# Fox attention sample windows: overlap the next query broadcast and the first key-page product with the current window's softmax, with the last pipelined trip peeled off

A Trainium2 kernel in raw Bass, reviewed for correctness before it was run.

## The reference

~~~python
import math
import jax, jax.numpy as jnp
from jax import lax
import numpy as np
D_MODEL = 1024
BATCH = 1
SEQ = 256
DEPTH = 2
DEC_BATCH = 8
DEC_SEQ = 1
PAST_LEN = 1024
PAGE_SIZE = 128
N_A_LAYERS = DEPTH // 2
N_B_LAYERS = DEPTH - N_A_LAYERS
RET_HEADS = D_MODEL // 256
RET_DK = D_MODEL // RET_HEADS
RET_DV = 2 * RET_DK
RET_CHUNK = 128
ROPE_BASE = 10000.0
FOX_HEADS = D_MODEL // 64
FOX_HD = 64
Q_BLOCK = 128
N_GROUPS = 4
EXPERTS_PER_GROUP = 8
N_EXPERTS = N_GROUPS * EXPERTS_PER_GROUP
TOP_K_INNER = 2
D_EXPERT = D_MODEL // 4
EPS = 1e-6
NEG_INF = -1e30
kernel_name = 'yoco_retnet_fox_hmoe_step'
def rmsnorm(x, g):
    xf = x.astype(jnp.float32)
    y = xf * lax.rsqrt(jnp.mean(xf * xf, axis=-1, keepdims=True) + EPS)
    return (y * g.astype(jnp.float32)).astype(x.dtype)
def adaln(c, w, b, n):
    m = jax.nn.silu(c) @ w + b
    return jnp.split(m[:, None, :], n, axis=-1)
def modulate(h, shift, scale):
    return h * (1.0 + scale) + shift
def rotary(x, pos):
    half = x.shape[-1] // 2
    inv = ROPE_BASE ** (-jnp.arange(half, dtype=jnp.float32) / half)
    ang = pos.astype(jnp.float32)[:, None] * inv[None, :]
    cos = jnp.cos(ang)[None, :, None, :]
    sin = jnp.sin(ang)[None, :, None, :]
    x1, x2 = x[..., :half], x[..., half:]
    return jnp.concatenate([x1 * cos - x2 * sin, x1 * sin + x2 * cos], axis=-1)
def retention_log_gamma():
    return jnp.log(1.0 - 2.0 ** (-5.0 - jnp.arange(RET_HEADS, dtype=jnp.float32)))
def retention_chunk(S, q, k, v, log_gamma):
    L = q.shape[1]
    t = jnp.arange(L, dtype=jnp.float32)
    rel = t[:, None] - t[None, :]
    decay = jnp.where(rel >= 0, jnp.exp(log_gamma[:, None, None] * jnp.maximum(rel, 0.0)), 0.0)
    a = jnp.einsum('bihd,bjhd->bhij', q, k) * decay[None]
    inner = jnp.einsum('bhij,bjhv->bihv', a, v)
    q_dec = jnp.exp((t[:, None] + 1.0) * log_gamma[None, :])
    cross = jnp.einsum('bihd,bhdv->bihv', q * q_dec[None, :, :, None], S)
    k_dec = jnp.exp((L - 1.0 - t)[:, None] * log_gamma[None, :])
    S_new = jnp.exp(L * log_gamma)[None, :, None, None] * S + jnp.einsum('bjhd,bjhv->bhdv', k * k_dec[None, :, :, None], v)
    return inner + cross, S_new
def retention_mixer(h, pos, S0, w_in, w_out):
    B, L, _ = h.shape
    qd = RET_HEADS * RET_DK
    vd = RET_HEADS * RET_DV
    proj = h @ w_in
    q, k, v, g = jnp.split(proj, [qd, 2 * qd, 2 * qd + vd], axis=-1)
    q = rotary(q.reshape(B, L, RET_HEADS, RET_DK).astype(jnp.float32), pos)
    k = rotary(k.reshape(B, L, RET_HEADS, RET_DK).astype(jnp.float32), pos) * (RET_DK ** -0.5)
    v = v.reshape(B, L, RET_HEADS, RET_DV).astype(jnp.float32)
    lg = retention_log_gamma()
    if S0 is None:
        S0 = jnp.zeros((B, RET_HEADS, RET_DK, RET_DV), jnp.float32)
    else:
        S0 = S0.astype(jnp.float32)
    if L > RET_CHUNK and L % RET_CHUNK == 0:
        nc = L // RET_CHUNK
        def to_chunks(t):
            return jnp.moveaxis(t.reshape(B, nc, RET_CHUNK, *t.shape[2:]), 1, 0)
        def step(S, qkv):
            o, S = retention_chunk(S, qkv[0], qkv[1], qkv[2], lg)
            return S, o
        S, o = lax.scan(step, S0, (to_chunks(q), to_chunks(k), to_chunks(v)))
        o = jnp.moveaxis(o, 0, 1).reshape(B, L, RET_HEADS, RET_DV)
    else:
        o, S = retention_chunk(S0, q, k, v, lg)
    o = o * lax.rsqrt(jnp.mean(o * o, axis=-1, keepdims=True) + EPS)
    o = o.reshape(B, L, vd).astype(h.dtype) * jax.nn.silu(g)
    return o @ w_out, S
def fox_block(q, k, v, Fq, Fk, q_pos, k_pos):
    s = jnp.einsum('bqhd,bkhd->bhqk', q, k).astype(jnp.float32) * (FOX_HD ** -0.5)
    s = s + jnp.swapaxes(Fq, 1, 2)[..., :, None] - jnp.swapaxes(Fk, 1, 2)[..., None, :]
    s = jnp.where((k_pos[None, :] <= q_pos[:, None])[None, None], s, NEG_INF)
    p = jax.nn.softmax(s, axis=-1)
    return jnp.einsum('bhqk,bkhd->bqhd', p.astype(v.dtype), v)
def fox_attention(q, k, v, Fq, Fk, q_pos, k_pos):
    B, Lq = q.shape[0], q.shape[1]
    if Lq > Q_BLOCK and Lq % Q_BLOCK == 0:
        nb = Lq // Q_BLOCK
        qb = jnp.moveaxis(q.reshape(B, nb, Q_BLOCK, *q.shape[2:]), 1, 0)
        Fqb = jnp.moveaxis(Fq.reshape(B, nb, Q_BLOCK, Fq.shape[-1]), 1, 0)
        pb = q_pos.reshape(nb, Q_BLOCK)
        out = lax.map(lambda a: fox_block(a[0], k, v, a[1], Fk, a[2], k_pos), (qb, Fqb, pb))
        return jnp.moveaxis(out, 0, 1).reshape(q.shape)
    return fox_block(q, k, v, Fq, Fk, q_pos, k_pos)
def fox_mixer(h, shared, pos, w_q, w_o):
    k_all, v_all, F = shared
    B, L, _ = h.shape
    Lk = k_all.shape[1]
    q = (h @ w_q).reshape(B, L, FOX_HEADS, FOX_HD)
    o = fox_attention(q, k_all, v_all, F[:, Lk - L:], F, pos, jnp.arange(Lk))
    return o.reshape(B, L, FOX_HEADS * FOX_HD) @ w_o
def build_shared_kv(x, c, past, p):
    B, L, _ = x.shape
    sh, sc = adaln(c, p['w_kvmod'], p['b_kvmod'], 2)
    n = modulate(rmsnorm(x, p['g_kv']), sh, sc)
    k, v = jnp.split(n @ p['w_kv'], 2, axis=-1)
    k = k.reshape(B, L, FOX_HEADS, FOX_HD)
    v = v.reshape(B, L, FOX_HEADS, FOX_HD)
    logf = jax.nn.log_sigmoid((n @ p['w_f']).astype(jnp.float32) + p['b_f'].astype(jnp.float32))
    if past is None:
        k_all, v_all, lf_all = k, v, logf
    else:
        k_all = jnp.concatenate([past[0].astype(k.dtype), k], axis=1)
        v_all = jnp.concatenate([past[1].astype(v.dtype), v], axis=1)
        lf_all = jnp.concatenate([past[2].astype(jnp.float32), logf], axis=1)
    F = jnp.cumsum(lf_all, axis=1)
    return (k, v, logf), (k_all, v_all, F)
def hier_moe(h, w_rg, w_re, w_gate, w_up, w_down):
    B, L, _ = h.shape
    lg = (h @ w_rg).astype(jnp.float32)
    pg = jax.nn.softmax(lg, axis=-1)
    _, gi = lax.top_k(lg, 1)
    g_onehot = jax.nn.one_hot(gi[..., 0], N_GROUPS, dtype=jnp.float32)
    p_group = jnp.sum(pg * g_onehot, axis=-1, keepdims=True)
    le = (h @ w_re).astype(jnp.float32).reshape(B, L, N_GROUPS, EXPERTS_PER_GROUP)
    le_sel = jnp.einsum('blge,blg->ble', le, g_onehot)
    tv, ti = lax.top_k(le_sel, TOP_K_INNER)
    w_sel = jax.nn.softmax(tv, axis=-1) * p_group
    ids = gi * EXPERTS_PER_GROUP + ti
    gates = jnp.einsum('blk,blke->ble', w_sel, jax.nn.one_hot(ids, N_EXPERTS, dtype=jnp.float32))
    a = jax.nn.silu(h @ w_gate) * (h @ w_up)
    a = (a.reshape(B, L, N_EXPERTS, D_EXPERT) * gates[..., None].astype(a.dtype)).reshape(B, L, N_EXPERTS * D_EXPERT)
    return a @ w_down
def trunk(x, c, ret_state, past, p):
    B, L, _ = x.shape
    P = 0 if past is None else past[0].shape[1]
    pos = P + jnp.arange(L)
    new_ret = []
    kv_rows = None
    shared = None
    for l in range(DEPTH):
        sh1, sc1, g1, sh2, sc2, g2 = adaln(c, p['w_mod'][l], p['b_mod'][l], 6)
        if l < N_A_LAYERS:
            h = modulate(rmsnorm(x, p['g_mix'][l]), sh1, sc1)
            s0 = None if ret_state is None else ret_state[l]
            o, s_new = retention_mixer(h, pos, s0, p['w_ret_in'][l], p['w_ret_out'][l])
            new_ret.append(s_new)
        else:
            if l == N_A_LAYERS:
                kv_rows, shared = build_shared_kv(x, c, past, p)
            h = modulate(rmsnorm(x, p['g_mix'][l]), sh1, sc1)
            o = fox_mixer(h, shared, pos, p['w_fq'][l - N_A_LAYERS], p['w_fo'][l - N_A_LAYERS])
        x = x + g1 * o
        h = modulate(rmsnorm(x, p['g_ffn'][l]), sh2, sc2)
        x = x + g2 * hier_moe(h, p['w_rg'][l], p['w_re'][l], p['w_e_gate'][l], p['w_e_up'][l], p['w_e_down'][l])
    y = rmsnorm(x, p['g_final'])
    return y, jnp.stack(new_ret, axis=0), kv_rows
def setup_inputs(seed: int = 0) -> dict:
    key = jax.random.key(seed)
    ks = jax.random.split(key, 32)
    D = D_MODEL
    n_pages = PAST_LEN // PAGE_SIZE
    n_used = DEC_BATCH * n_pages
    n_pool = (n_used * 5) // 4
    qd = RET_HEADS * RET_DK
    vd = RET_HEADS * RET_DV
    fd = FOX_HEADS * FOX_HD
    ef = N_EXPERTS * D_EXPERT
    nrm = jax.random.normal
    page_table = jax.random.permutation(ks[9], n_pool)[:n_used].reshape(DEC_BATCH, n_pages).astype(jnp.int32)
    return {
        'x_prompt': nrm(ks[0], (BATCH, SEQ, D), jnp.float32),
        'x_sample': nrm(ks[1], (DEC_BATCH, DEC_SEQ, D), jnp.float32),
        'c_prompt': nrm(ks[2], (BATCH, D), jnp.float32),
        'c_sample': nrm(ks[3], (DEC_BATCH, D), jnp.float32),
        'state_ret': nrm(ks[4], (N_A_LAYERS, DEC_BATCH, RET_HEADS, RET_DK, RET_DV), jnp.float32) * (RET_DK ** -0.5),
        'cache_k': nrm(ks[5], (n_pool, PAGE_SIZE, FOX_HEADS, FOX_HD), jnp.float32),
        'cache_v': nrm(ks[6], (n_pool, PAGE_SIZE, FOX_HEADS, FOX_HD), jnp.float32),
        'cache_logf': jax.nn.log_sigmoid(2.5 + nrm(ks[7], (n_pool, PAGE_SIZE, FOX_HEADS), jnp.float32)),
        'page_table': page_table,
        'w_mod': nrm(ks[10], (DEPTH, D, 6 * D), jnp.float32) * D ** -0.5,
        'b_mod': 0.01 * nrm(ks[11], (DEPTH, 6 * D), jnp.float32),
        'g_mix': 1.0 + 0.01 * nrm(ks[12], (DEPTH, D), jnp.float32),
        'g_ffn': 1.0 + 0.01 * nrm(ks[13], (DEPTH, D), jnp.float32),
        'w_ret_in': nrm(ks[14], (N_A_LAYERS, D, 2 * qd + 2 * vd), jnp.float32) * D ** -0.5,
        'w_ret_out': nrm(ks[15], (N_A_LAYERS, vd, D), jnp.float32) * vd ** -0.5,
        'g_kv': 1.0 + 0.01 * nrm(ks[16], (D,), jnp.float32),
        'w_kvmod': nrm(ks[17], (D, 2 * D), jnp.float32) * D ** -0.5,
        'b_kvmod': 0.01 * nrm(ks[18], (2 * D,), jnp.float32),
        'w_kv': nrm(ks[19], (D, 2 * fd), jnp.float32) * D ** -0.5,
        'w_f': nrm(ks[20], (D, FOX_HEADS), jnp.float32) * D ** -0.5,
        'b_f': jax.random.uniform(ks[21], (FOX_HEADS,), jnp.float32, 1.0, 4.0),
        'w_fq': nrm(ks[22], (N_B_LAYERS, D, fd), jnp.float32) * D ** -0.5,
        'w_fo': nrm(ks[23], (N_B_LAYERS, fd, D), jnp.float32) * fd ** -0.5,
        'w_rg': nrm(ks[24], (DEPTH, D, N_GROUPS), jnp.float32) * D ** -0.5,
        'w_re': nrm(ks[25], (DEPTH, D, N_EXPERTS), jnp.float32) * D ** -0.5,
        'w_e_gate': nrm(ks[26], (DEPTH, D, ef), jnp.float32) * D ** -0.5,
        'w_e_up': nrm(ks[27], (DEPTH, D, ef), jnp.float32) * D ** -0.5,
        'w_e_down': nrm(ks[28], (DEPTH, ef, D), jnp.float32) * D_EXPERT ** -0.5,
        'g_final': 1.0 + 0.01 * nrm(ks[29], (D,), jnp.float32),
    }
def reference(x_prompt, x_sample, c_prompt, c_sample, state_ret, cache_k, cache_v, cache_logf, page_table,
              w_mod, b_mod, g_mix, g_ffn, w_ret_in, w_ret_out, g_kv, w_kvmod, b_kvmod, w_kv, w_f, b_f,
              w_fq, w_fo, w_rg, w_re, w_e_gate, w_e_up, w_e_down, g_final):
    p = dict(w_mod=w_mod, b_mod=b_mod, g_mix=g_mix, g_ffn=g_ffn, w_ret_in=w_ret_in, w_ret_out=w_ret_out,
             g_kv=g_kv, w_kvmod=w_kvmod, b_kvmod=b_kvmod, w_kv=w_kv, w_f=w_f, b_f=b_f, w_fq=w_fq, w_fo=w_fo,
             w_rg=w_rg, w_re=w_re, w_e_gate=w_e_gate, w_e_up=w_e_up, w_e_down=w_e_down, g_final=g_final)
    y_prompt, state_ret_prompt, kv_p = trunk(x_prompt, c_prompt, None, None, p)
    nb, n_pages = page_table.shape
    past_len = n_pages * PAGE_SIZE
    past_k = cache_k[page_table].reshape(nb, past_len, FOX_HEADS, FOX_HD)
    past_v = cache_v[page_table].reshape(nb, past_len, FOX_HEADS, FOX_HD)
    past_lf = cache_logf[page_table].reshape(nb, past_len, FOX_HEADS)
    y_sample, state_ret_sample, kv_s = trunk(x_sample, c_sample, state_ret, (past_k, past_v, past_lf), p)
    k_prompt, v_prompt, logf_prompt = kv_p
    k_sample, v_sample, logf_sample = kv_s
    return (y_prompt, y_sample, state_ret_prompt, state_ret_sample, k_prompt, v_prompt, logf_prompt, k_sample, v_sample, logf_sample)
_drawn_inputs = setup_inputs
def setup_inputs(seed=0):
    import zlib
    import numpy as np
    out = dict(_drawn_inputs(seed))
    spreads = {}
    factors = {'g_kv': 4.602, 'b_kvmod': 3.46, 'g_final': 5.776}
    for name, (base, spread) in spreads.items():
        noise = np.random.default_rng([zlib.crc32(name.encode()), seed]).standard_normal(out[name].shape)
        drawn = base * np.exp(spread * noise) if base else spread * noise
        out[name] = __import__('jax').numpy.asarray(drawn.astype(out[name].dtype))
    for name, factor in factors.items():
        out[name] = (out[name] * factor).astype(out[name].dtype)
    return out
~~~

## The kernel before

This version passed the check below.

Parts that the change does not touch are left out, as marked.

~~~python
from contextlib import ExitStack
import numpy as np
import concourse.bass as bass
from concourse import mybir
F32 = mybir.dt.float32
I32 = mybir.dt.int32
ALU = mybir.AluOpType
ACT = mybir.ActivationFunctionType
AX = mybir.AxisListType.X
ds = bass.ds
P = 128
D = 1024
KT = D // P
TP, NS = 256, 8
T = TP + NS
NC = 1 + NS
RH, RK, RV = 4, 256, 512
RVT = RH * RV // P
FH, HD = 16, 64
PAST, PAGE = 1024, 128
NPG = PAST // PAGE
NPAGES = NS * NPG
NG, EG = 4, 8
NE = NG * EG
FF = D // 4
EPS = 1e-6
NEG = -1e30
R = 6
SW = 2048
PICKS = 2 * T
WIN = 128
XW = PICKS // (WIN + 1)
NW = NE + XW
PC = -(-PICKS // P)
PROWS = [min(P, PICKS - c * P) for c in range(PC)]
TROWS = [min(P, T - c * P) for c in range(3)]
S_MOD0, S_RET, S_RO, S_MOE0 = 0, 24, 72, 88
S_KV = S_MOE0 + 3 * NE
S_FQ = S_KV + 8
S_FO = S_FQ + 4
S_MOE1 = S_FO + 4
SLOTS = S_MOE1 + 3 * NE
GAMMA = [1.0 - 2.0 ** (-5.0 - h) for h in range(RH)]
CONST = {}
# ... lines 45 to 51 left out
N_CONST = _at
GU_SLOT = [6 * (e // 2) + 2 * (e % 2) for e in range(NE)]
DN_SLOT = [6 * (e // 2) + 4 + e % 2 for e in range(NE)]
GU_LAST, DN_LAST = GU_SLOT[-1], DN_SLOT[-1]
V_BMOD, V_BKV, V_GAIN, V_BF = 0, 96, 112, 160
N_VEC = 161
G_MIX0, G_MIX1, G_FFN0, G_FFN1, G_KV, G_FINAL = range(6)
SH1, SC1, GT1, SH2, SC2, GT2 = range(6)
class Turns:
    def __init__(self):
        self.count = [0] * 8
        self.at = {}
    def add(self, key, bank):
        self.at[key] = (bank, self.count[bank], 0)
        self.count[bank] += 1
    def loop(self, steps, jobs):
        first = list(self.count)
        per = [sum(b == bank for _, b in jobs) for bank in range(8)]
        for key, bank in jobs:
            self.at[key] = (bank, self.count[bank], per[bank])
            self.count[bank] += 1
        self.count = [f + steps * n for f, n in zip(first, per)]
L = [0, 1, 2, 3]
X0, X1, X2, M = 4, 5, 6, 7
def plan_turns():
    t = Turns()
    t.loop(24 // R, [(("row0", r), (X1, X2)[r % 2]) for r in range(R)] + [("mod0", M)])
    t.add(("rms", 0), X0)
    t.add("mod1", M)
    for i in range(8):
        for m in range(2):
            t.add(("qk", i, m), L[(2 * i + m) % 4])
    for i in range(8):
        for c in range(2):
            t.add(("v", i, c), L[(2 * i + c) % 4])
        t.add(("vs", i), (X0, X1)[i % 2])
    t.add(("past", 0), X0)
    t.add(("past", 1), X1)
    t.add("past_total", X0)
    for i in range(16):
        t.add(("row1", i), X2)
    for h in range(RH):
        t.add(("ra", h), X0)
        t.add(("rk", h), X1)
        for v in range(4):
            t.add(("ro", h, v), L[v])
        for s in range(2):
            t.add(("rs", h, s), X2)
    for i in range(8):
        for u in range(4):
            t.add(("vb", 4 * i + u), X0)
        for m in range(2):
            t.add(("g", i, m), L[(2 * i + m) % 4])
        t.add(("row1", 16 + i), X2)
    for h in range(RH):
        t.add(("os", h), X1)
        t.add(("osT", h), X1)
    for h in range(RH):
        t.add(("gn", h), L[h])
# ... lines 111 to 116 left out
    def moe(l):
        t.add(("rms", 1 + 2 * l), X0)
        t.add(("logits", l), X1)
        t.add(("logitsT", l), X1)
        t.add(("count", l), X2)
        for c in range(3):
            for i in range(2):
                t.add(("ht", l, c, i), L[(2 * c + i) % 4])
        t.add(("place", l), X0)
        for k in range(KT):
            for i in range(2):
                t.add(("sorted", l, k, i), (2 * k + i) % 8)
        t.loop(NE // 2, [(("GU", l, 0), L[0]), (("GU", l, 1), L[1]), (("aT", l, 0), L[2]), (("aT", l, 1), L[3])] +
               [(("Y", l, e, i), (X0, X1, X2, M)[2 * e + i]) for e in range(2) for i in range(2)])
        for c in range(PC):
            t.add(("gT", l, c), L[c % 4])
        for k in range(KT):
            t.add(("sum", l, k), k)
    moe(0)
    t.add(("rms", 2), X0)
    t.add("flogit", X1)
    t.add("logfT", X2)
    t.add("F", X0)
    for i in range(4):
        for m in range(2):
            t.add(("fk", i, m), L[(2 * i + m) % 4])
    for i in range(4):
        for c in range(2):
            t.add(("fv", i, c), L[(2 * i + c) % 4])
        t.add(("fvs", i), (X0, X1)[i % 2])
    for i in range(4):
        for m in range(2):
            t.add(("fq", i, m), L[(2 * i + m) % 4])
    t.add("own_score", X1)
    t.add("own_F", X2)
    t.add("fvsT", X0)
    t.add(("qrow", 0), X1)
    t.add(("qrow", 1), X2)
    t.add(("qb", 0, "pre"), X0)
    t.add(("qb", 1, "pre"), X1)
    def window(tag):
        values = [(("pv", 0, tag), X2), (("pv", 1, tag), M)]
        heads = [(("ps", 0, tag), L[0]), (("ps", 1, tag), L[1]), (("pT", 0, tag), L[2]), (("pT", 1, tag), L[3]),
                 (("po", 0, tag), L[0]), (("po", 1, tag), L[1])]
        scores = [(("mxT", tag), X0), (("mxb", tag), X1), (("qb", 0, tag), X0), (("qb", 1, tag), X1),
                  (("den", tag), X0)]
        turned = [(("oT", tag), X1)]
        return {"first": heads + scores, "mid": values + heads + scores + turned, "last": values + turned}[tag]
    for key, bank in window("first"):
        t.add(key, bank)
    t.loop(NS - 1, window("mid"))
    for key, bank in window("last"):
        t.add(key, bank)
    for n in range(4):
        for m in range(2):
            t.add(("fout", n, m), L[(2 * n + m) % 4])
    moe(1)
    t.add(("rms", 4), X0)
    return t.at
class Steps:
    def __init__(self, eng, sem):
        self.eng, self.sem, self.n, self.offset = eng, sem, 0, None
    def step(self, ins):
        ins.then_inc(self.sem, 1)
        self.n += 1
    def wait(self):
        self.eng.wait_ge(self.sem, self.n if self.offset is None else self.offset + self.n)
    def enter(self, it, per):
        self.offset, self.per, self.start = it * per, per, self.n
    def leave(self, steps):
        assert self.n - self.start == self.per, (self.n - self.start, self.per)
        self.n += self.per * (steps - 1)
        self.offset = None
def build(nc, consts, x_in, c_in, vecs, wsmall, wstream, kcache, vcache, lfcache, ptable, state,
# ... lines 191 to 193 left out
    with ctx:
        def sb(name, shape, dt=F32):
            return ctx.enter_context(nc.sbuf_tensor(name, shape, dt))
        def sem(name):
            return ctx.enter_context(nc.semaphore(name))
        y_rows = nc.dram_tensor("y_rows", (PICKS + WIN, D), F32, kind="Internal").ap()
# ... lines 200 to 221 left out
        class Region:
            def __init__(self, start):
                self.at = start
            def take(self, *shape, rows=P):
# ... lines 226 to 231 left out
                if len(shape) == 3:
                    a = a.rearrange("p (a b c) -> p a b c", a=shape[0], b=shape[1])
                return a
        ret = Region(0)
        qk = ret.take(2 * KT, T)
# ... lines 237 to 337 left out
        bank = [ctx.enter_context(nc.psum_tensor(f"bank{i}", [P, 512], F32)) for i in range(8)]
# ... lines 339 to 432 left out
        def _(sp):
# ... lines 434 to 441 left out
            def stream(lo, hi):
# ... lines 443 to 448 left out
                for n in range(lo + laps * R, hi):
                    sp.wait_ge(slot_used, n - R + 1)
                    sp.dma_start(ring[:, n % R, :], wstream[n]).then_inc(slot_in[n % R], 16)
            def key_page(b, j, first=False):
                page = sp.value_load(page_ids[0:1, ds(b * NPG + j, 1)], min_val=0, max_val=kcache.shape[0] - 1)
                if not first:
                    sp.wait_ge(k_used, b * NPG + (j - 3))
                sp.dma_start(kpg[:, j % 4, :], kcache[ds(page, 1)].rearrange("a p n -> p (a n)")) \
                    .then_inc(k_in[j % 4], 16)
# ... lines 458 to 465 left out
            for j in range(4, NPG):
                key_page(0, j)
            with sp.Fori(0, NS - 1) as it:
                for j in range(NPG):
                    key_page(it + 1, j)
            stream(S_MOE1 + 1, SLOTS)
        @block.gpsimd
        def _(pool):
            pool.dma_start(page_ids[:], ptable).then_inc(ids_in, 16)
            pool.wait_ge(ids_in, 16)
            with pool.Fori(0, NPAGES) as j:
                page = pool.value_load(page_ids[0:1, ds(j, 1)], min_val=0, max_val=kcache.shape[0] - 1)
                pool.dma_start(past_lf.rearrange("p b g h -> p (b g) h")[:, ds(j, 1), :].rearrange("p a h -> p (a h)"),
                               lfcache[ds(page, 1)].rearrange("a p h -> p (a h)")).then_inc(lf_in, 16)
            def state_of(u):
                return u % NS * RH + u // NS
            for u in range(4):
                pool.dma_start(st[:, u, :, :], state[state_of(u)]).then_inc(state_in[u], 16)
# ... lines 484 to 495 left out
            def page_of(j):
                return pool.value_load(page_ids[0:1, ds(j, 1)], min_val=0, max_val=kcache.shape[0] - 1)
            def load_page(ring_, cache, sems, r, page):
                pool.dma_start(ring_[:, r, :], cache[ds(page, 1)].rearrange("a p n -> p (a n)")).then_inc(sems[r], 16)
# ... lines 500 to 505 left out
            def store_windows(l):
                pool.wait_ge(windows_ready, l + 1)
                with pool.Fori(0, NE // 2) as it:
                    first = [pool.value_load(start_ids[0:1, ds(it * 2 + e, 1)], min_val=0, max_val=PICKS)
                             for e in range(2)]
                    for e in range(2):
                        moved(pool, ("Y", l, e, 0), it)
                        moved(pool, ("Y", l, e, 1), it)
                        pool.wait_ge(y_stored[1 - e], it * 16 + 16 * (l * (NE // 2) + e))
                        pool.dma_start(y_rows[ds(first[e], WIN)], y_sb[:, e, :]).then_inc(y_stored[e], 16)
                for e in range(2):
                    pool.wait_ge(y_stored[e], 16 * (l + 1) * (NE // 2))
                with pool.If(further(pool, l) > 0):
                    with pool.Fori(0, XW) as i:
                        gu = pool.value_load(extra_ids[0:1, ds(i, 1)], min_val=0, max_val=GU_LAST)
                        down = pool.value_load(extra_ids[0:1, ds(i + XW, 1)], min_val=0, max_val=DN_LAST)
# ... lines 522 to 531 left out
                        pool.dma_start(y_rows[ds(to, WIN)], y_sb[:, 0, :]).then_inc(far_stored[l], 16)
                        pool.wait_ge(far_stored[l], i * 16 + 16)
                pool.wait_ge(xw_ready, (l + 1) * (NE + 2))
                for c, rows in enumerate(PROWS):
                    pool.dma_start(y_sorted[0:rows, c, :], y_rows[c * P:c * P + rows]).then_inc(y_in[c], 16)
            store_windows(0)
            def values_of(b, j, tag=None, it=None):
                page = page_of(b * NPG + j)
                if j >= 4:
                    pool.wait_ge(v_used, b * (NPG - 1) + (j - 3))
                elif j < 3:
                    pool.wait_ge(v_used, b * (NPG - 1) + (j + 5 - (NPG - 1)))
                else:
                    result(pool, ("pv", 1, tag), it)
                load_page(vpg, vcache, v_in, j % 4, page)
            with pool.Fori(0, NS - 1) as it:
                b = it + 1
                for j in range(NPG):
                    if j < 4:
                        values_of(it, 4 + j)
                    else:
                        values_of(b, j - 4, "mid", it)
            for j in range(4, NPG):
                values_of(NS - 1, j)
            store_windows(1)
            for r in range(4):
                pool.wait_ge(state_out[r], 16 * NS * RH // 4)
        @block.tensor
        def _(pe):
            first_of_slot = [False]
            def mm(out, w, rhs, start, stop, done=None):
                ins = nc.tensor.matmul(out, w, rhs, start=start, stop=stop, skip_group_check=True)
                if first_of_slot[0]:
                    ins.then_inc(slot_used, 1)
                    first_of_slot[0] = False
                elif done is not None:
                    ins.then_inc(done, 1)
            def turned(out, rows, n, waits, done=None):
                if waits:
                    ins = nc.tensor.matmul(out, rows, ident[0:n, 0:n], start=True, stop=True)
# ... lines 572 to 581 left out
            def begin(key, it=None):
                b, n = turn(key, it)
                if it is not None or n > 0:
                    pe.wait_ge(drained[b], n)
                return bank[b], filled[b]
            def rms(r):
                ps, full = begin(("rms", r))
# ... lines 589 to 597 left out
            def mod_rows(key, n, it=None, blocks=range(KT)):
                w = slot(n)
                b, _ = turn(key, it)
                ps, full = begin(key, it) if blocks[0] == 0 else (bank[b], filled[b])
                for k in blocks:
                    mm(ps[0:NC, 0:256], cs[:, k, :], w[:, k, :], k == 0, k == KT - 1,
                       full if k == KT - 1 else None)
            def mod_turn(key, buf, ps, tile, done=None, it=None):
                moved(pe, key, it)
                for m in range(2):
                    turned(ps[:, (tile + m) * NC:(tile + m + 1) * NC], mrow[0:NC, buf, m * P:(m + 1) * P], NC,
                           m == 0, done if m else None)
            pe.wait_ge(cond_ready, 1)
# ... lines 611 to 622 left out
            mod0_lap(0)
            with pe.Fori(1, 24 // R) as it:
                mod0_lap(it)
            rms(0)
# ... lines 627 to 633 left out
            def mod1_turn(i):
                mod_turn(("row1", i), i % 2, mod1_ps, 2 * i, mod1_full if i == 23 else None)
            def values(key, skey, n, src, i):
                w = slot(n)
                for c in range(2):
# ... lines 639 to 902 left out
            for i in range(4):
                take_slot(S_KV + 4 + i)
                if i == 0:
# ... lines 906 to 909 left out
                    nc.tensor.matmul(ps[0:FH, P:TP], lf_tok[:, 1, :], c_("upto")[:, 0:P], start=False, stop=True,
                                     skip_group_check=True).then_inc(full, 1)
                values("fv", "fvs", S_KV + 4 + i, n2, i)
            pe.wait_ge(h_ready, 4)
            for i in range(4):
# ... lines 915 to 932 left out
            for i in range(2):
# ... lines 934 to 936 left out
                ins.then_inc(full, 1)
            def query_everywhere(tag, b, it=None):
                pe.wait_ge(one_ready, b + 1)
                for i in range(2):
                    ps, full = begin(("qb", i, tag), it)
                    mm(ps[:], ones[0:NS, :], q_one[:, i * 512:(i + 1) * 512], True, True, full)
            query_everywhere("pre", 0)
            def window(tag, b, it=None):
                def value_page(j):
                    if tag == "first":
                        return
                    if j == 0:
                        pe.wait_ge(pd_ready, b)
# ... lines 950 to 952 left out
                    for i in range(2):
                        bk = at[("pv", i, tag)][0]
                        mm(bank[bk][0:FH, :], pD[:, j * FH:(j + 1) * FH], vpg[:, j % 4, i * 512:(i + 1) * 512],
                           j == 0, j == NPG - 1, filled[bk] if j == NPG - 1 else v_used if i else None)
                def head_scores(hh):
                    if tag == "last":
                        return
                    pe.wait_ge(staged, b * 3 + 3)
                    pe.wait_ge(negF_ready, b + 1)
# ... lines 962 to 968 left out
                def head_turn(hh):
                    if tag == "last":
                        return
                    ps, full = begin(("pT", hh, tag), it)
                    pe.wait_ge(p_ready, b * 2 + (hh + 1))
# ... lines 974 to 976 left out
                def head_values(hh):
                    if tag == "last":
                        return
                    moved(pe, ("pT", hh, tag), it)
                    ps, full = begin(("po", hh, tag), it)
                    rows = slice(64 * hh, 64 * hh + 64)
                    mm(ps[rows, 0:TP], v_st[:, 0, rows], pT_sb[:, hh, 0:TP], True, False)
                    mm(ps[rows, P:TP], v_st[:, 1, rows], pT_sb[:, hh, TP:3 * P], False, True, full)
                value_page(0)
                head_scores(0)
                value_page(1)
                head_scores(1)
                value_page(2)
                value_page(3)
                head_turn(0)
                value_page(4)
                head_turn(1)
                head_values(0)
                value_page(5)
                head_values(1)
                value_page(6)
                value_page(7)
                if tag != "last":
                    ps, full = begin(("mxT", tag), it)
                    pe.wait_ge(mxp_ready, b + 1)
                    nc.tensor.transpose(ps[0:FH, 0:P], mxp, ident).then_inc(full, 1)
                    pe.wait_ge(mxd_ready, b + 1)
                    ps, full = begin(("mxb", tag), it)
                    mm(ps[:, 0:FH], ones[0:FH, :], mxd, True, True, full)
                    query_everywhere(tag, b + 1, it)
                    pe.wait_ge(psm_ready, b + 1)
                    ps, full = begin(("den", tag), it)
                    mm(ps[:, 0:FH], ones, psm, True, True, full)
                if tag != "first":
                    moved(pe, ("pv", 0, tag), it)
                    moved(pe, ("pv", 1, tag), it)
                    ps, full = begin(("oT", tag), it)
                    for t in range(KT):
                        turned(ps[:, t * FH:(t + 1) * FH], o_row[:, t * P:(t + 1) * P], FH, t == 0,
                               full if t == KT - 1 else None)
            window("first", 0)
            with pe.Fori(0, NS - 1) as it:
                window("mid", it + 1, it)
            window("last", NS)
            pe.wait_ge(sample_done, NS)
            for hh in range(2):
                moved(pe, ("po", hh, "mid"), NS - 2)
            for n in range(4):
                take_slot(S_FO + n)
                for m in range(2):
                    columns(("fout", n, m), S_FO + n, m, fo)
            moe(1, S_MOE1)
            rms(4)
        @block.scalar
        def _(act):
            def copy(out, in_, scale=None):
                if scale is None:
                    return nc.scalar.activation(out, in_, ACT.Copy)
                return nc.scalar.activation(out, in_, ACT.Copy, scale=scale)
            act.wait_ge(cond_in, 16)
            nc.scalar.activation(cs[:], cs[:], ACT.Silu).then_inc(cond_ready, 1)
            act.wait_ge(consts_in, 48)
            eps = c_("eps")
            def mod_rows(key, buf, it=None):
                ps = result(act, key, it)
                copy(mrow[0:NC, buf, :], ps[0:NC, 0:256]).then_inc(free(key), 1)
            with act.Fori(0, 24 // R) as it:
                for r in range(R):
                    mod_rows(("row0", r), r % 2, it)
# ... lines 1046 to 1098 left out
            def moe(l):
# ... lines 1100 to 1119 left out
                def window_turned(e, it):
                    ps = result(act, ("aT", l, e), it)
                    copy(aff_T[:, e, :, :], ps[:, 0:2 * P].rearrange("p (m n) -> p m n", m=2)) \
                        .then_inc(free(("aT", l, e)), 1)
                with act.Fori(0, NE // 2) as it:
                    for e in range(2):
                        ps = result(act, ("GU", l, e), it)
# ... lines 1127 to 1131 left out
                    half_out(1, it)
                with act.If(further(act, l) > 0):
                    with act.Fori(0, XW) as i:
                        act.wait_ge(far_product[l], i * 3 + 1)
                        nc.scalar.activation(act_g[:, 0, :], bank[0][:, 0:FF], ACT.Silu).then_inc(far_silu[l], 1)
                for s, rows in enumerate(PROWS):
                    ps = result(act, ("gT", l, s))
# ... lines 1139 to 1169 left out
            moved(act, ("fq", 3, 1))
            def query_everywhere(tag, it=None):
                for i in range(2):
                    ps = result(act, ("qb", i, tag), it)
                    copy(qb[:, i * 512:(i + 1) * 512], ps[:]).then_inc(free(("qb", i, tag)), 1)
            query_everywhere("pre")
            def window(tag, b, it=None):
                if tag != "last":
                    copy(q_st, fq[:, ds(b, 1), 0:TP].rearrange("p a n -> p (a n)")).then_inc(staged, 1)
                    copy(k_st, fk[:, ds(b, 1), 0:TP].rearrange("p a n -> p (a n)")).then_inc(staged, 1)
                    copy(v_st, fv[:, :, ds(b * P, P)]).then_inc(staged, 1)
                    for hh in range(2):
                        act.wait_ge(neg_max, b * 2 + (hh + 1))
                        nc.scalar.activation(p_sb[:, hh, 0:P], s_sb[:, hh, 0:P], ACT.Exp, bias=hneg[:, hh, 0:1],
                                             accum_out=hsum[:, hh, 0:1])
                        nc.scalar.activation(p_sb[:, hh, P:3 * P], s_sb[:, hh, P:3 * P], ACT.Exp,
                                             bias=hneg[:, hh, 1:2], accum_out=hsum[:, hh, 1:2]).then_inc(p_raw, 1)
                    for hh in range(2):
                        ps = result(act, ("pT", hh, tag), it)
                        copy(pT_sb[:, hh, :], ps[:, 0:3 * P]).then_inc(free(("pT", hh, tag)), 1)
                    for hh in range(2):
                        rows = slice(64 * hh, 64 * hh + 64)
                        ps = result(act, ("po", hh, tag), it)
                        copy(fo[rows, ds(b, 1), 0:TP].rearrange("p a n -> p (a n)"), ps[rows, 0:TP]) \
                            .then_inc(free(("po", hh, tag)), 1)
                if tag != "last":
                    act.wait_ge(shifted, b + 1)
                    nc.scalar.activation(pE, sF, ACT.Exp)
                    nc.scalar.activation(pO, sO, ACT.Exp).then_inc(pE_ready, 1)
                    query_everywhere(tag, it)
                if tag != "first":
                    for i in range(2):
                        ps = result(act, ("pv", i, tag), it)
                        copy(o_row[:, i * 512:(i + 1) * 512], ps[0:FH, :]).then_inc(free(("pv", i, tag)), 1)
                if tag != "last":
                    act.wait_ge(pE_ready, b + 1)
                    copy(pD, pE).then_inc(pd_ready, 1)
            window("first", 0)
            with act.Fori(0, NS - 1) as it:
                window("mid", it + 1, it)
            window("last", NS)
            moe(1)
            rms(4)
            act.wait_ge(h_ready, 6)
            act.dma_start(y_out, h[:]).then_inc(stored, 16)
            act.wait_ge(stored, 16 * 3)
            act.wait_ge(lf_stored, 16)
        @block.vector
        def _(dve):
            own_steps = Steps(dve, dve_steps)
            step, wait = own_steps.step, own_steps.wait
            tt, stt, tsc = nc.vector.tensor_tensor, nc.vector.scalar_tensor_tensor, nc.vector.tensor_scalar
            dve.wait_ge(consts_in, 48)
            def add_bias(key, out, tiles, v0):
                ps = result(dve, key)
                tt(out, ps[:, 0:tiles * NC].rearrange("p (t c) -> p t c", c=NC),
                   bc(vec[:, v0:v0 + tiles].unsqueeze(2), [P, tiles, NC]), ALU.add).then_inc(free(key), 1)
            with dve.Fori(0, 24 // R) as it:
                ps = result(dve, "mod0", it)
                tiles = 2 * R
# ... lines 1230 to 1335 left out
            add_bias("kvmod", kvmod[:], 16, V_BKV)
            def first_max(v, most, is_max, weight, first, best):
                n = v.shape[2]
                step(nc.vector.tensor_reduce(best[0], v, AX, ALU.max))
# ... lines 1340 to 1348 left out
            def moe(l):
# ... lines 1350 to 1470 left out
                with dve.If(further(dve, l) > 0):
                    dve.wait_ge(y_stored[0], 16 * (l + 1) * (NE // 2))
                    with dve.Fori(0, XW) as i:
                        start = start_of(ds(i + NE, 1))
                        nc.vector.tensor_copy(xw[:, 0, :, :], x_sorted[:, :, ds(start, WIN)]).then_inc(far_moved[l], 1)
                        dve.wait_ge(far_product[l], i * 3 + 1)
                        dve.wait_ge(far_silu[l], i + 1)
                        tt(aff[:, 0, :], bank[0][:, FF:2 * FF], act_g[:, 0, :], ALU.mult).then_inc(far_moved[l], 1)
                        dve.wait_ge(far_product[l], i * 3 + 2)
                        nc.vector.tensor_copy(aff_T[:, 0, :, :], bank[2][:, 0:2 * P].rearrange("p (m n) -> p m n", m=2)) \
                            .then_inc(far_moved[l], 1)
                        dve.wait_ge(far_product[l], i * 3 + 3)
                        dve.wait_ge(far_stored[l], i * 16)
                        for n in range(2):
                            ins = nc.vector.tensor_copy(y_sb[:, 0, n * 512:(n + 1) * 512], bank[4 + n][:])
                        ins.then_inc(far_moved[l], 1)
                gate = mod[l][:, 8 * GT2:8 * GT2 + 8, :]
# ... lines 1488 to 1538 left out
            dve.wait_ge(vs_stored, 16)
            def one_query(b):
                tsc(q_one, q_row, ident[0:NS, ds(b, 1)], None, ALU.mult).then_inc(one_ready, 1)
            one_query(0)
            moved(dve, ("qb", 0, "pre"))
            moved(dve, ("qb", 1, "pre"))
            half = [slice(64 * r, 64 * r + 64) for r in range(2)]
            def by_half(a, r):
                return a[half[r]].rearrange("p (t r) -> p r t", r=2)[:, r, :]
            def window(tag, b, it=None):
                if tag != "first":
                    dve.wait_ge(pd_ready, b)
                    wait()
                    step(nc.vector.tensor_copy(pO1, pO))
                    wait()
                    step(nc.vector.tensor_copy(dinv1, dinv))
                if tag != "last":
                    for hh in range(2):
                        ins = tsc(negF[:, hh, :], Fsb, c_("negeye", FH)[:, ds(b * 2 + hh, 1)], None, ALU.mult)
                    ins.then_inc(negF_ready, 1)
                def multiply(j):
                    dve.wait_ge(k_in[j % 4], b * 32 + 16 * (j // 4 + 1))
                    tt(prod[:, j % 2, :], kpg[:, j % 4, :], qb, ALU.mult).then_inc(k_used, 1)
                def add_up(j):
                    dve.wait_ge(k_used, b * NPG + (j + 1))
                    step(nc.vector.tensor_reduce(sc[:, j * FH:(j + 1) * FH],
                                                 prod[:, j % 2, :].rearrange("p (h d) -> p h d", h=FH), AX, ALU.add))
                def head_max(hh):
                    ps = result(dve, ("ps", hh, tag), it)
                    tt(s_sb[:, hh, :], ps[:, 0:3 * P], c_("causal"), ALU.add).then_inc(free(("ps", hh, tag)), 1)
                    moved(dve, ("ps", hh, tag), it)
                    nc.vector.tensor_reduce(hmax[:, hh, 0:1], s_sb[:, hh, 0:P], AX, ALU.max)
                    step(nc.vector.tensor_reduce(hmax[:, hh, 1:2], s_sb[:, hh, P:3 * P], AX, ALU.max))
                    wait()
                    tsc(hneg[:, hh, :], hmax[:, hh, :], -1.0, None, ALU.mult).then_inc(neg_max, 1)
                def norm_p(hh):
                    dve.wait_ge(p_raw, b * 2 + (hh + 1))
                    step(nc.vector.reciprocal(hinv[:, hh, :], hsum[:, hh, :]))
                    wait()
                    tsc(p_sb[:, hh, 0:P], p_sb[:, hh, 0:P], hinv[:, hh, 0:1], None, ALU.mult)
                    tsc(p_sb[:, hh, P:3 * P], p_sb[:, hh, P:3 * P], hinv[:, hh, 1:2], None, ALU.mult) \
                        .then_inc(p_ready, 1)
                if tag != "last":
                    multiply(0)
                    for j in range(1, NPG + 1):
                        if j < NPG:
                            if j > 1:
                                wait()
                            multiply(j)
                        add_up(j - 1)
                        if j in (2, 3):
                            head_max(j - 2)
                        if j in (4, 5):
                            norm_p(j - 4)
                    one_query(b + 1)
                    wait()
                    step(tt(sF, sc, past_F[:, ds(b, 1), :].rearrange("p a c -> p (a c)"), ALU.subtract))
                    wait()
                    nc.vector.tensor_reduce(mxp, sF.rearrange("p (g h) -> p h g", g=NPG), AX, ALU.max) \
                        .then_inc(mxp_ready, 1)
                    ps = result(dve, ("mxT", tag), it)
                    nc.vector.tensor_reduce(mx1, ps[0:FH, 0:P], AX, ALU.max).then_inc(free(("mxT", tag)), 1)
                    moved(dve, ("mxT", tag), it)
                    tsc(mxd, ident[0:FH, 0:FH], mx1, None, ALU.mult).then_inc(mxd_ready, 1)
                    ps = result(dve, ("mxb", tag), it)
                    own_b = s_own[:, ds(b, 1), :].rearrange("p a h -> p (a h)")
                    tt(mx, ps[:, 0:FH], own_b, ALU.max).then_inc(free(("mxb", tag)), 1)
                    moved(dve, ("mxb", tag), it)
                    tt(sF.rearrange("p (g h) -> p g h", g=NPG), sF.rearrange("p (g h) -> p g h", g=NPG),
                       bc(mx.unsqueeze(1), [P, NPG, FH]), ALU.subtract)
                    tt(sO, own_b, mx, ALU.subtract).then_inc(shifted, 1)
                    dve.wait_ge(pE_ready, b + 1)
                    nc.vector.tensor_reduce(psm, pE.rearrange("p (g h) -> p h g", g=NPG), AX, ALU.add) \
                        .then_inc(psm_ready, 1)
                    ps = result(dve, ("den", tag), it)
                    tt(den, ps[:, 0:FH], pO, ALU.add).then_inc(free(("den", tag)), 1)
                    moved(dve, ("den", tag), it)
                    step(nc.vector.reciprocal(dinv, den))
                if tag != "first":
                    for r in range(2):
                        step(tt(oO[half[r]], by_half(pO1, r),
                                fvs[half[r], :, ds(b - 1, 1)].rearrange("p t a -> p (t a)"), ALU.mult))
                    ps = result(dve, ("oT", tag), it)
                    wait()
                    for r in range(2):
                        ins = tt(oS[half[r]], ps[half[r], r:r + (FH + 2) * (KT - 1) + 1:FH + 2], oO[half[r]], ALU.add)
                    ins.then_inc(free(("oT", tag)), 1)
                    moved(dve, ("oT", tag), it)
                    for r in range(2):
                        ins = tt(fo[half[r], :, ds(b + (TP - 1), 1)].rearrange("p t a -> p (t a)"), oS[half[r]],
                                 by_half(dinv1, r), ALU.mult)
                    ins.then_inc(sample_done, 1)
            window("first", 0)
            with dve.Fori(0, NS - 1) as it:
                own_steps.enter(it, 18)
                window("mid", it + 1, it)
                own_steps.leave(NS - 1)
            window("last", NS)
            residual("fout", mod[1][:, 8 * GT1:8 * GT1 + 8, :])
            moe(1)
            normalise(4)
            wait()
            tt(h[:], xn[:], bc(gain[G_FINAL].unsqueeze(2), [P, KT, T]), ALU.mult).then_inc(h_ready, 1)
def constants():
    c = np.zeros((P, N_CONST), np.float32)
    def put(name, value):
        a, n = CONST[name]
        c[:, a:a + n] = value
    i = np.arange(P)
    put("ident", np.eye(P))
    put("ones", 1.0)
    put("half0", (i < 64)[:, None])
# ... lines 1651 to 1676 left out
    put("back", np.concatenate([gu, gu, dn, dn]))
    return c
def features(a):
    return np.ascontiguousarray(a.reshape(a.shape[0], -1, P).transpose(2, 1, 0))
def column_slots(w):
    return w.reshape(KT, P, -1, 256).transpose(2, 1, 0, 3).reshape(-1, P, SW)
def weight_stream(w_mod, w_kvmod, w_ret_in, w_ret_out, w_kv, w_fq, w_fo, w_gate, w_up, w_down):
    s = np.empty((SLOTS, P, SW), np.float32)
# ... lines 1685 to 1692 left out
    for l, base in ((0, S_MOE0), (1, S_MOE1)):
# ... lines 1694 to 1696 left out
        m[:, 4:6] = w_down[l].reshape(NE // 2, 2, 2, P, D).transpose(0, 1, 3, 2, 4).reshape(NE // 2, 2, P, SW)
    return s
def kernel(x_prompt, x_sample, c_prompt, c_sample, state_ret, cache_k, cache_v, cache_logf, page_table,
           w_mod, b_mod, g_mix, g_ffn, w_ret_in, w_ret_out, g_kv, w_kvmod, b_kvmod, w_kv, w_f, b_f,
           w_fq, w_fo, w_rg, w_re, w_e_gate, w_e_up, w_e_down, g_final):
    import concourse.bacc as bacc
    from concourse.bass_utils import run_bass_kernel_spmd
    a = {k: np.asarray(v) for k, v in locals().items() if k not in ("bacc", "run_bass_kernel_spmd")}
# ... lines 1705 to 1735 left out
    for name, v in ins.items():
        v = np.ascontiguousarray(v)
        arrays[name] = v
        args.append(nc.dram_tensor(name, v.shape, mybir.dt.from_np(v.dtype), kind="ExternalInput").ap())
    for name, shape in outs.items():
        args.append(nc.dram_tensor(name, shape, F32, kind="ExternalOutput").ap())
# ... lines 1742 to 1752 left out
~~~

## The change

The change shortens the serial part of each sample window. The broadcast of the next sample's query moves to banks L[2] and L[3], starts before the max and denominator exchange, and is copied into `qb` as soon as the current key products are done. VectorE then does page 0 of the next sample while it waits for TensorE and ScalarE. An `"end"` window is peeled from the loop because its successor has no key pages.

~~~diff
--- before.py
+++ after.py
@@ -156,17 +156,17 @@
     t.add(("qb", 1, "pre"), X1)
     def window(tag):
         values = [(("pv", 0, tag), X2), (("pv", 1, tag), M)]
         heads = [(("ps", 0, tag), L[0]), (("ps", 1, tag), L[1]), (("pT", 0, tag), L[2]), (("pT", 1, tag), L[3]),
-                 (("po", 0, tag), L[0]), (("po", 1, tag), L[1])]
-        scores = [(("mxT", tag), X0), (("mxb", tag), X1), (("qb", 0, tag), X0), (("qb", 1, tag), X1),
-                  (("den", tag), X0)]
+                  (("po", 0, tag), L[0]), (("po", 1, tag), L[1]), (("qb", 0, tag), L[2]), (("qb", 1, tag), L[3])]
+        scores = [(("mxT", tag), X0), (("mxb", tag), X1), (("den", tag), X0)]
         turned = [(("oT", tag), X1)]
-        return {"first": heads + scores, "mid": values + heads + scores + turned, "last": values + turned}[tag]
+        return {"first": heads + scores, "mid": values + heads + scores + turned,
+                "end": values + heads + scores + turned, "last": values + turned}[tag]
     for key, bank in window("first"):
         t.add(key, bank)
-    t.loop(NS - 1, window("mid"))
-    for key, bank in window("last"):
+    t.loop(NS - 2, window("mid"))
+    for key, bank in window("end") + window("last"):
         t.add(key, bank)
     for n in range(4):
         for m in range(2):
             t.add(("fout", n, m), L[(2 * n + m) % 4])
@@ -543,15 +543,17 @@
                     pool.wait_ge(v_used, b * (NPG - 1) + (j + 5 - (NPG - 1)))
                 else:
                     result(pool, ("pv", 1, tag), it)
                 load_page(vpg, vcache, v_in, j % 4, page)
-            with pool.Fori(0, NS - 1) as it:
-                b = it + 1
+            def next_values(tag, b, it=None):
                 for j in range(NPG):
                     if j < 4:
-                        values_of(it, 4 + j)
+                        values_of(b - 1, 4 + j)
                     else:
-                        values_of(b, j - 4, "mid", it)
+                        values_of(b, j - 4, tag, it)
+            with pool.Fori(0, NS - 2) as it:
+                next_values("mid", it + 1, it)
+            next_values("end", NS - 1)
             for j in range(4, NPG):
                 values_of(NS - 1, j)
             store_windows(1)
             for r in range(4):
@@ -996,15 +998,15 @@
                 head_values(1)
                 value_page(6)
                 value_page(7)
                 if tag != "last":
+                    query_everywhere(tag, b + 1, it)
                     ps, full = begin(("mxT", tag), it)
                     pe.wait_ge(mxp_ready, b + 1)
                     nc.tensor.transpose(ps[0:FH, 0:P], mxp, ident).then_inc(full, 1)
                     pe.wait_ge(mxd_ready, b + 1)
                     ps, full = begin(("mxb", tag), it)
                     mm(ps[:, 0:FH], ones[0:FH, :], mxd, True, True, full)
-                    query_everywhere(tag, b + 1, it)
                     pe.wait_ge(psm_ready, b + 1)
                     ps, full = begin(("den", tag), it)
                     mm(ps[:, 0:FH], ones, psm, True, True, full)
                 if tag != "first":
@@ -1014,14 +1016,15 @@
                     for t in range(KT):
                         turned(ps[:, t * FH:(t + 1) * FH], o_row[:, t * P:(t + 1) * P], FH, t == 0,
                                full if t == KT - 1 else None)
             window("first", 0)
-            with pe.Fori(0, NS - 1) as it:
+            with pe.Fori(0, NS - 2) as it:
                 window("mid", it + 1, it)
+            window("end", NS - 1)
             window("last", NS)
             pe.wait_ge(sample_done, NS)
             for hh in range(2):
-                moved(pe, ("po", hh, "mid"), NS - 2)
+                moved(pe, ("po", hh, "end"))
             for n in range(4):
                 take_slot(S_FO + n)
                 for m in range(2):
                     columns(("fout", n, m), S_FO + n, m, fo)
@@ -1192,22 +1195,24 @@
                         ps = result(act, ("po", hh, tag), it)
                         copy(fo[rows, ds(b, 1), 0:TP].rearrange("p a n -> p (a n)"), ps[rows, 0:TP]) \
                             .then_inc(free(("po", hh, tag)), 1)
                 if tag != "last":
+                    act.wait_ge(k_used, b * NPG + NPG)
+                    query_everywhere(tag, it)
                     act.wait_ge(shifted, b + 1)
                     nc.scalar.activation(pE, sF, ACT.Exp)
                     nc.scalar.activation(pO, sO, ACT.Exp).then_inc(pE_ready, 1)
-                    query_everywhere(tag, it)
                 if tag != "first":
                     for i in range(2):
                         ps = result(act, ("pv", i, tag), it)
                         copy(o_row[:, i * 512:(i + 1) * 512], ps[0:FH, :]).then_inc(free(("pv", i, tag)), 1)
                 if tag != "last":
                     act.wait_ge(pE_ready, b + 1)
                     copy(pD, pE).then_inc(pd_ready, 1)
             window("first", 0)
-            with act.Fori(0, NS - 1) as it:
+            with act.Fori(0, NS - 2) as it:
                 window("mid", it + 1, it)
+            window("end", NS - 1)
             window("last", NS)
             moe(1)
             rms(4)
             act.wait_ge(h_ready, 6)
@@ -1555,12 +1560,12 @@
                 if tag != "last":
                     for hh in range(2):
                         ins = tsc(negF[:, hh, :], Fsb, c_("negeye", FH)[:, ds(b * 2 + hh, 1)], None, ALU.mult)
                     ins.then_inc(negF_ready, 1)
-                def multiply(j):
+                def multiply(j, b=b):
                     dve.wait_ge(k_in[j % 4], b * 32 + 16 * (j // 4 + 1))
                     tt(prod[:, j % 2, :], kpg[:, j % 4, :], qb, ALU.mult).then_inc(k_used, 1)
-                def add_up(j):
+                def add_up(j, b=b):
                     dve.wait_ge(k_used, b * NPG + (j + 1))
                     step(nc.vector.tensor_reduce(sc[:, j * FH:(j + 1) * FH],
                                                  prod[:, j % 2, :].rearrange("p (h d) -> p h d", h=FH), AX, ALU.add))
                 def head_max(hh):
@@ -1578,20 +1583,24 @@
                     tsc(p_sb[:, hh, 0:P], p_sb[:, hh, 0:P], hinv[:, hh, 0:1], None, ALU.mult)
                     tsc(p_sb[:, hh, P:3 * P], p_sb[:, hh, P:3 * P], hinv[:, hh, 1:2], None, ALU.mult) \
                         .then_inc(p_ready, 1)
                 if tag != "last":
-                    multiply(0)
+                    if tag == "first":
+                        multiply(0)
+                        add_up(0)
                     for j in range(1, NPG + 1):
                         if j < NPG:
-                            if j > 1:
+                            if j > 2:
                                 wait()
                             multiply(j)
-                        add_up(j - 1)
+                        if j > 1:
+                            add_up(j - 1)
                         if j in (2, 3):
                             head_max(j - 2)
                         if j in (4, 5):
                             norm_p(j - 4)
-                    one_query(b + 1)
+                        if j == 5:
+                            one_query(b + 1)
                     wait()
                     step(tt(sF, sc, past_F[:, ds(b, 1), :].rearrange("p a c -> p (a c)"), ALU.subtract))
                     wait()
                     nc.vector.tensor_reduce(mxp, sF.rearrange("p (g h) -> p h g", g=NPG), AX, ALU.max) \
@@ -1599,15 +1608,21 @@
                     ps = result(dve, ("mxT", tag), it)
                     nc.vector.tensor_reduce(mx1, ps[0:FH, 0:P], AX, ALU.max).then_inc(free(("mxT", tag)), 1)
                     moved(dve, ("mxT", tag), it)
                     tsc(mxd, ident[0:FH, 0:FH], mx1, None, ALU.mult).then_inc(mxd_ready, 1)
+                    if tag != "end":
+                        for i in range(2):
+                            moved(dve, ("qb", i, tag), it)
+                        multiply(0, b + 1)
                     ps = result(dve, ("mxb", tag), it)
                     own_b = s_own[:, ds(b, 1), :].rearrange("p a h -> p (a h)")
                     tt(mx, ps[:, 0:FH], own_b, ALU.max).then_inc(free(("mxb", tag)), 1)
                     moved(dve, ("mxb", tag), it)
                     tt(sF.rearrange("p (g h) -> p g h", g=NPG), sF.rearrange("p (g h) -> p g h", g=NPG),
                        bc(mx.unsqueeze(1), [P, NPG, FH]), ALU.subtract)
                     tt(sO, own_b, mx, ALU.subtract).then_inc(shifted, 1)
+                    if tag != "end":
+                        add_up(0, b + 1)
                     dve.wait_ge(pE_ready, b + 1)
                     nc.vector.tensor_reduce(psm, pE.rearrange("p (g h) -> p h g", g=NPG), AX, ALU.add) \
                         .then_inc(psm_ready, 1)
                     ps = result(dve, ("den", tag), it)
@@ -1628,12 +1643,13 @@
                         ins = tt(fo[half[r], :, ds(b + (TP - 1), 1)].rearrange("p t a -> p (t a)"), oS[half[r]],
                                  by_half(dinv1, r), ALU.mult)
                     ins.then_inc(sample_done, 1)
             window("first", 0)
-            with dve.Fori(0, NS - 1) as it:
+            with dve.Fori(0, NS - 2) as it:
                 own_steps.enter(it, 18)
                 window("mid", it + 1, it)
-                own_steps.leave(NS - 1)
+                own_steps.leave(NS - 2)
+            window("end", NS - 1)
             window("last", NS)
             residual("fout", mod[1][:, 8 * GT1:8 * GT1 + 8, :])
             moe(1)
             normalise(4)
~~~

## The check

The check is the build for the chip, then a run in the instruction-level simulator with its race detector on. The run must end, and the outputs must be finite and agree with the reference within bounds. The ways it can end:

A. it passes
B. a data race: two accesses to the same memory (SBUF, PSUM or DRAM) that nothing orders, a PSUM bank conflict among them
C. a semaphore race: a wait that different increments can meet, or an increment or clear that is not ordered with a wait and can change what the wait sees
D. deadlock or hang: instructions wait on each other for ever, whether the build finds the cycle, the simulator stops, or the run times out
E. NaN or inf turns up in an output or on the way
F. wrong values: finite, but they differ from the reference by more than the check allows
G. a read of memory that was never written or still holds another tile's data, or an access out of bounds
H. the build refuses the kernel: no space, an operand or instruction that the hardware rules do not allow, or a check of the builder such as low-precision accumulation
I. the chip stops the program with an error

## The review, before the run

**PSUM turns.**
- L[2] now carries `pT0, qb0` and L[3] carries `pT1, qb1`. X0 carries `mxT, den` and X1 carries `mxb, oT`.
- TensorE issues each bank's turns in that order, since `query_everywhere` comes after `head_turn` and before `mxT`.
- `begin` waits for the previous drain. `t.loop(NS - 2, ...)`, then `"end"` and `"last"`, matches six trips plus two straight windows on every engine. Safe.

**`qb`.**
- ScalarE overwrites it after `act.wait_ge(k_used, b * NPG + NPG)`. That count is 8b+8, reached only when `multiply(7)` of window b is done.
- `multiply(0, b + 1)` follows `moved` on both halves, so it reads the new query and cannot satisfy the ScalarE wait early. Safe.

**`q_one`.** `one_query(b + 1)` at `j == 5` overwrites what TensorE read one window earlier. VectorE already waited for both `qb` drains of that window, or of `"pre"`. TensorE waits for `one_ready` at b+2. Safe.

**Key pages.** Page (b+1, 0) needs `k_in[0]` at 32(b+1)+16. SP may issue it once `k_used` reaches 8b+5. The reload for page (b+1, 4) waits for 8b+9, which is `multiply(0, b + 1)`. Safe.

**`sc`.** `add_up(0, b + 1)` rewrites its first columns after the `sF` subtraction that read them, with a `wait()` between. Safe.

**Step count.** A mid trip has 2 copies, 7 sums, 2 maxima, 2 reciprocals, `sF`, `add_up(0, b + 1)`, `dinv` and 2 `oO`. That is 18, as `enter(it, 18)` asserts. `leave(NS - 2)` matches the six trips.

**GpSimd and the tail.**
- `next_values("end", NS - 1)` loads pages (6, 4..7) and (7, 0..3), and the last loop loads (7, 4..7).
- `sample_done` still reaches 8 and `k_used` reaches 64.
- The zero query for b = 8 existed before and is never multiplied.

**Deadlock.** TensorE reaches `mxT` without needing the `qb` copy. ScalarE needs VectorE's eight products and TensorE's broadcast before copying `qb`. VectorE's wait for that copy comes after all eight. `shifted` and `pE_ready` follow in order. No cycle found.

**`prod`, the doubtful place.** It has two slots, `prod[:, j % 2, :]`.
- The old loop ran `multiply(1)`, `add_up(0)`, then `if j > 1: wait()`, then `multiply(2)`. That wait protected slot 0, which `add_up(0)` reads and `multiply(2)` overwrites.
- The condition is now `if j > 2`. In `"mid"` and `"end"` this holds: `add_up(0, b)` ran in the previous window, and the `wait()` opening the new window covers its step.
- The `"first"` window has no earlier window. It runs `multiply(0)`, `add_up(0)`, `multiply(1)`, `multiply(2)`. `add_up(0)` raises `dve_steps` to n, but nothing waits for n before `multiply(2)`.
- The waits in between are `k_in[1]` and `k_in[2]` at 16, which come from DMAs issued independently. The `k_used >= 1` wait inside `add_up(0)` orders only `multiply(0)` before the sum. So the read of slot 0 and its overwrite have only VectorE program order between them.

Whether the detector accepts program order for a write after a read is the question. The Trainium skill's "VectorE: DVE Perf Modes" shows that queue order does not make a same-engine read after a write safe; it does not measure this direction. The passing version points the other way from trust. Its `wait()` before each reused `prod` slot has no purpose except this hazard, because `add_up` gets its read-after-write order from `k_used`. Every other same-engine reuse in the visible window code, such as `pO1`, `dinv1`, `oO` and `sc`, is also fenced. Values would probably be right in order, so a report of an unordered access is likelier than a wrong output.

The least trusted place is `if j > 2: wait()` combined with the `tag == "first"` prologue.

A 0.30, B 0.59, C 0.02, D 0.03, E 0.01, F 0.02, G 0.01, H 0.01, I 0.01

Forecast: B

## The result

The version failed with a data race.

~~~text
RaceCondition: Single-core race (core 0)
WRITE(h) without proper synchronization with prior op READ(h) which is DVE instruction #460, but this WRITE is only synchronized with DVE instructions through #459.
Prior Instruction I-6315 : DVE TensorReduce wait:S[k_used]>=1 out=[dt.float32@arena_set+16433:[[26600, 128], [1, 16]]] in=[dt.float32@h_set:[[2112, 128], [64, 16], [1, 64]]] op=AluOpType.add axis=AxisListType.X  update:S[dve_steps]++1
Current Instruction I-6319 : DVE TensorTensor wait:S[k_in2]>=16 out=[dt.float32@h_set:[[2112, 128], [1, 1024]]] in=[dt.float32@arena_set+20456:[[26600, 128], [1, 1024]], dt.float32@xn_set:[[2112, 128], [1, 1024]]] op=AluOpType.mult  update:S[k_used]++1
~~~

## The repair

A later version passed the same check. Against the failing version:

~~~diff
--- before.py
+++ after.py
@@ -1583,19 +1583,19 @@
                     tsc(p_sb[:, hh, 0:P], p_sb[:, hh, 0:P], hinv[:, hh, 0:1], None, ALU.mult)
                     tsc(p_sb[:, hh, P:3 * P], p_sb[:, hh, P:3 * P], hinv[:, hh, 1:2], None, ALU.mult) \
                         .then_inc(p_ready, 1)
                 if tag != "last":
                     if tag == "first":
                         multiply(0)
                         add_up(0)
                     for j in range(1, NPG + 1):
                         if j < NPG:
-                            if j > 2:
+                            if j > 1:
                                 wait()
                             multiply(j)
                         if j > 1:
                             add_up(j - 1)
                         if j in (2, 3):
                             head_max(j - 2)
                         if j in (4, 5):
                             norm_p(j - 4)
                         if j == 5:
~~~

## Why

**The buffer.** `multiply(j)` writes a product into `prod[:, j % 2, :]` and `add_up(j)` sums it into `sc`. With two slots, `multiply(2)` overwrites what `add_up(0)` reads. The tool calls the memory `h_set`, so `prod` lies in the storage of `h`.

**The order before the change.** For j = 1 the loop ran `multiply(1)`, then `add_up(0)`. For j = 2 it ran `if j > 1: wait()` before `multiply(2)`. `add_up` is a counted step on `dve_steps`, so that `wait()` held `multiply(2)` until `add_up(0)` had finished reading.

**The order after it.** Product 0 and its sum normally belong to the previous window (`multiply(0, b + 1)` and `add_up(0, b + 1)`). The loop still starts at product 1 but no longer runs `add_up(0)`, and the fence became `if j > 2: wait()`.

That is enough in `"mid"` and `"end"`. There `add_up(0, b)` is a step of an earlier window, and the `wait()` after `dve.wait_ge(pd_ready, b)` covers every earlier step.

The `"first"` window shares the loop but has no earlier window. Its own prologue runs page 0, and VectorE issues:

- `multiply(0)`
- `add_up(0)`, after `k_used` >= 1
- `multiply(1)`, after `k_in[1]` >= 16
- `multiply(2)`, after `k_in[2]` >= 16, with no `wait()`

**How the message follows.** The prior read I-6315 is a `TensorReduce` with `S[k_used]>=1` and `update:S[dve_steps]++1`. `add_up` waits for `b * NPG + (j + 1)`, which is 1 only at b = 0, j = 0. The write I-6319 is a `TensorTensor` with `S[k_in2]>=16`. `multiply` waits for `b * 32 + 16 * (j // 4 + 1)` on `k_in[j % 4]`, which fits b = 0, j = 2. Both touch `h_set` at the same start.

The latest VectorE completion known at the write is the one behind `k_used` >= 1, namely `multiply(0)`. In the code it stands directly before `add_up(0)`, which agrees with "only synchronized with DVE instructions through #459" when the read is #460. The two `k_in` waits prove that DMAs landed, not that the sum has finished. `k_used` is raised by `multiply`, not by `add_up`, and its count of 1 comes from `multiply(0)`, issued before the sum, so that wait cannot show that the sum has finished.

**The repair.** Its one changed line restores `if j > 1:`. In `"first"` at j = 2, `wait()` now waits for the count that includes `add_up(0)`, so the read completes before `multiply(2)` may write. This is a real completion wait, not a silenced check.

In `"mid"` and `"end"` the same line adds a wait for steps already issued. The ordering there did not need it. A `wait()` adds no step, so `enter(it, 18)` is unaffected. A variant that waits at j = 2 only when `tag == "first"` should also serve (not run).

Nothing else in the change was altered: the bank moves, the peeled `"end"` window, the earlier `qb` copy and the default argument `b=b` all stand in the version that passed.

**Not settled.** The record of the failing run is this report alone, so it does not show whether the sums would have been wrong. The cost of the extra wait in the later windows is not shown either.

## On a chip

Nothing shown proves harm on a chip. The Trainium skill's "VectorE: DVE Perf Modes" measures stale data for a same-engine read after a write with no semaphore, and says one intervening VectorE op removes it. Here the hazard is a write after a read with `multiply(1)` between the two, a direction that page does not measure, so only the checker's objection is established.

## The review in hindsight

The review forecast B and named the exact pair: `add_up(0)` reading slot 0 of `prod` and `multiply(2)` overwriting it in the `"first"` window.

The deciding step was to ask, for each tag separately, what the changed condition `if j > 2` relies on. For `"mid"` and `"end"` it found the earlier window's `add_up(0, b)` and the opening `wait()`. For `"first"` it found neither. It then listed the waits that remain, `k_in[1]`, `k_in[2]` and `k_used >= 1`, and observed that none is raised by the sum.

It left open whether the detector accepts program order for a write after a read. It leaned to B, at 0.59 against 0.30 for a pass, from the passing version, whose `wait()` before each reused slot it read as serving no other hazard. That inference was right: the tool credited VectorE only through #459.

The other areas it closed (turns, `qb`, `q_one`, key pages, step count, tail) are unchanged in the version that passed, so those findings stood. No real flaw shows.

## What to carry to other kernels

When work is moved into the previous trip of a pipeline, the first trip has no previous trip, so a prologue must do that work. Re-derive every fence for that prologue separately, even when it shares the loop body. For a two-slot buffer, name the last reader and find the wait or explicit drain before the overwrite that shows it done. A count raised by a producer issued before the reader, or by a DMA issued independently of the reader, does not show that the reader is done, and this race detector does not accept program order between two VectorE compute instructions in its place.
